# A change to a kernel

A Trainium2 kernel in raw Bass. Each change is traced through the code before it is run; then its result is given, and at the end why.

## The inputs

From the reference program:

~~~python
D_MODEL = 1024
BATCH = 1
SEQ = 256
DEPTH = 2
HEAD_DIM = 64
HEADS_PER_GROUP = 8
DILATION_GROUPS = ((128, 1), (512, 4), (2048, 16))
N_GROUPS = len(DILATION_GROUPS)
ATTN_WIDTH = N_GROUPS * HEADS_PER_GROUP * HEAD_DIM
ATTN_OUT_WIDTH = HEADS_PER_GROUP * HEAD_DIM
CONV_CH = D_MODEL
CONV_WIDTH = 31
D_FF = ((8 * D_MODEL // 3 + 255) // 256) * 256
IN_WIDTH = 3 * ATTN_WIDTH + 2 * CONV_CH + 2 * D_MODEL
ROPE_THETA = 10000.0
Q_BLOCK = 128
EPS = 1e-6
NEG = -1e30
MIX_WIDTH = D_MODEL
FOURIER_WIDTH = MIX_WIDTH // 2
N_HEADS = (MIX_WIDTH - FOURIER_WIDTH) // HEAD_DIM
N_KV_HEADS = 2
KV_GROUP = N_HEADS // N_KV_HEADS
WINDOW = 128
BLOCK = 128
D_FF_2 = 2816
CONV_WIDTH_2 = 3
Q_COLS = N_HEADS * HEAD_DIM
KV_COLS = N_KV_HEADS * HEAD_DIM
IN_COLS = FOURIER_WIDTH + Q_COLS + 2 * KV_COLS
_drawn_inputs = setup_inputs
def setup_inputs(seed=0):
    out = dict(first_inputs(seed))
    for name, value in second_inputs(seed + 1).items():
        if name != "x":
            out[name + "_2"] = value
    return out
def setup_inputs(seed=0):
    import zlib
    import numpy as np
    out = dict(_drawn_inputs(seed))
    spreads = {}
    factors = {'ffn1_norm': 3.976,
     'mix_norm': 4.738,
     'q_norm': 8.0,
     'k_norm': 8.0,
     'conv_ln_g': 3.813,
     'conv_ln_b': 3.227,
     'ffn2_norm': 4.735,
     'norm1_2': 3.7,
     'b_fourier_2': 3.787,
     'q_norm_2': 8.0,
     'k_norm_2': 8.0,
     'sink_2': 8.0,
     'g_fourier_out_2': 6.17,
     'g_attn_out_2': 5.374,
     'norm2_2': 5.554,
     'conv_b_2': 5.508}
    for name, (base, spread) in spreads.items():
        noise = np.random.default_rng([zlib.crc32(name.encode()), seed]).standard_normal(out[name].shape)
        drawn = base * np.exp(spread * noise) if base else spread * noise
        out[name] = __import__('jax').numpy.asarray(drawn.astype(out[name].dtype))
    for name, factor in factors.items():
        out[name] = (out[name] * factor).astype(out[name].dtype)
    return out
~~~

## The kernel

This version passes the check below. Parts that the changes do not touch are left out, as marked.

~~~python
import math
import numpy as np
import concourse.bass as bass
from concourse import mybir
F32 = mybir.dt.float32
F32R = mybir.dt.float32r
ALU = mybir.AluOpType
ACT = mybir.ActivationFunctionType
AX = mybir.AxisListType
P = 128
D = 1024
S = 256
KT = D // P
# ... lines 14 to 17 left out
HD = 64
HEADS = 8
GROUPS = 3
TAPS = 31
# ... lines 22 to 31 stand in the diff
V0 = QK0 + 12
GATE0 = V0 + 6
PROJ0 = GATE0 + 8
WOUT0 = PROJ0 + 12
# ... lines 36 to 47 left out
P1 = {}
P2 = {}
def _columns(table, spec):
    at = 0
# ... lines 52 to 55 left out
NP1 = _columns(P1, [("ffn1", 8), ("mix", 8), ("ffn2", 8), ("final", 8), ("glu_b", 16), ("qk_b", 24),
                    ("gate_b", 16), ("qk_g", 6), ("conv_w", 8 * TAPS), ("conv_b", 8), ("ln_g", 8),
                    ("ln_b", 8), ("proj_b", 8)])
NP2 = _columns(P2, [("norm1", 8), ("q_g", 1), ("k_g", 1), ("sink", 8), ("four_b", 4), ("four_g", 4),
# ... lines 60 to 66 stand in the diff
    return c in (B_K, B_V, B_SEQ) or B_WO0 <= c < B_FFN0
class Count:
    def __init__(self, start):
        self.n = dict(start)
        self.loops = []
        self.followed = set()
    def at(self, name, ahead=0):
        v = self.n.get(name, 0) + ahead
        for reg, per in self.loops:
            if per.get(name, 0):
                v = reg * per[name] + v
        return v
    def up(self, name, k=1):
        self.n[name] = self.n.get(name, 0) + k
        self.followed.add(name)
        return self.at(name)
    def enter(self, reg, per):
        self.loops.append((reg, per))
        before = dict(self.n), self.followed
        self.followed = set()
        return before
    def leave(self, before, times):
        _, per = self.loops.pop()
        before, outer = before
# ... lines 91 to 99 left out
PER_FFN2 = dict(_FFN_LOOP, tap0=2, conv3=2, link=2)
def _stream(chunks):
    return dict(hi=chunks, lo=chunks, pe=chunks, slot=chunks, load0=16 * chunks // 3,
                load1=16 * chunks // 3, load2=16 * chunks // 3)
def _ffns(n):
    return dict(half=n * (PAIRS - 1), up=n * JT, silu=n * JT, prod=n * JT, hidhi=n * JT, hid=n * JT, zero=n,
# ... lines 106 to 115 stand in the diff
    es=8, uhi=2, uh=2, ghi=4, g=4, fhi=2, f=2, yf=2, fsq=2, fstat=1, fstd=1, ysum=1, ystd=1, yn=1, mf=2,
    ya=2, yt=1, mixhi=4, mixh=4, tap0=JT, conv3=JT, link=1 + 2 + 1 + 1 + 2 * 3 + 16 + 16 + 1 + 1 + JT)
# ... lines 118 to 124 stand in the diff
def build(nc, d):
    sem = {n: nc.alloc_semaphore("s_" + n) for n in Semaphores.NAMES}
    load = [nc.alloc_semaphore(f"s_load{i}") for i in range(SLOTS)]
    state = {"at": -(-nc.sbuf_base // 64) * 64}
    def sb(name, shape, dt, at=None):
        size = int(np.prod(shape[1:])) * 4
        if at is None:
            at = state["at"]
            state["at"] += -(-size // 64) * 64
        return nc.alloc_sbuf_tensor_at(name, shape, dt, offset=at)
# ... lines 135 to 141 left out
    const = sb("const", [P, C["mask1"]], F32)
    eps = const[:, C["eps"]:C["eps"] + 1]
    ident_r = sb("ident_r", [P, P], F32R)
# ... lines 145 to 150 stand in the diff
    at_a = state["at"]
    qk = sb("qk", [P, 24, S], F32)
    s_hi = sb("s_hi", [P, KT, S], F32R, at_a)
    s_lo = sb("s_lo", [P, KT, S], F32R, at_a + KT * S * 4)
    at_v = state["at"]
    v_sb = sb("v", [P, 2, GROUPS * 512], F32)
# ... lines 157 to 162 left out
    at_u = state["at"]
    upad = sb("upad", [P, KT, UPW], F32)
    yt_hi = sb("yt_hi", [P, 4, S], F32R, at_u)
    yt_lo = sb("yt_lo", [P, 4, S], F32R, at_u + 4096)
    cv = sb("cv", [P, KT, S], F32)
# ... lines 168 to 173 stand in the diff
    qn = sb("qn", [P, 2, 2, S], F32)
# ... lines 175 to 180 stand in the diff
    f_hi = sb("f_hi", [P, 4, S], F32R, at_a)
    f_lo = sb("f_lo", [P, 4, S], F32R, at_a + 4096)
    qk2 = sb("qk2", [P, 5, S], F32, at_a + 8192)
# ... lines 184 to 186 left out
    g_hi = sb("g_hi", [P, 2, 2, 512], F32R, at_u)
    g_lo = sb("g_lo", [P, 2, 2, 512], F32R, at_u + 8192)
    yf = sb("yf", [P, 4, S], F32, at_u + 16384)
    mask2_in = sb("mask2_in", [P, 2 * S], F32, at_u + 16384)
    ysq = sb("ysq", [P, 4, S], F32, at_u + 20480)
    ya = sb("ya", [P, 4, S], F32, at_u + 24576)
    assert at_u + 28672 <= at_t
    bank = [nc.alloc_psum_tensor(f"bank{i}", [P, 512], F32) for i in range(8)]
    ident = const[:, C["ident"]:C["ident"] + P]
    ones = const[:, C["ones"]:C["ones"] + P]
    heads = const[:, C["heads"]:C["heads"] + P]
    rot = const[:, C["rot"]:C["rot"] + P]
    nmx, den, rden, mx, nsink, esink = (small[:, 16 * i:16 * i + 16] for i in range(6))
    def col(table, name, i=0):
        return prm[:, table[name] + i:table[name] + i + 1]
    def two(t):
        return t.rearrange("p (j s) -> p j s", j=2)
# ... lines 204 to 207 left out
    def sp_program(sp):
        cnt = Count({})
        sp.dma_start(x[:, :, :], d["x"]).then_inc(sem["xld"], 16)
        def chunk(c, src, half):
            sp.wait_ge(sem["lo"], cnt.up("lo"))
            w = CW // 2 if half else CW
            sp.dma_start(raw[:, c % SLOTS, 0:w], src[:, 0:w]).then_inc(load[c % SLOTS], 16)
        def ffn_stream(layer_reg, stream, cb, chunks):
            with sp.Fori(0, PAIRS) as i:
# ... lines 217 to 219 left out
                cnt.leave(before, PAIRS)
        with sp.Fori(0, L) as l:
            layer = cnt.enter(l, dict(lo=CHUNKS1))
# ... lines 223 to 228 stand in the diff
            cnt.leave(layer, L)
        with sp.Fori(0, L) as l:
            layer = cnt.enter(l, dict(lo=CHUNKS2))
            chunk(0, d["w2"][l * CHUNKS2], False)
            sp.dma_start(mask2_in[:, :], d["const"][:, C["mask2"]:NCONST]).then_inc(sem["bv"], 16)
# ... lines 234 to 239 left out
    def pe_program(pe):
        cnt = Count(dict(lo=SLOTS))
        mm = nc.tensor.matmul
        def mm3(out, w_hi, w_lo, a_hi, a_lo, start=False):
            mm(out, w_hi, a_hi, start=start, stop=False, skip_group_check=True)
            mm(out, w_hi, a_lo, start=False, stop=False, skip_group_check=True)
            return mm(out, w_lo, a_hi, start=False, stop=True, skip_group_check=True)
        def take(name, k=1):
            pe.wait_ge(sem[name], cnt.up(name, k))
# ... lines 249 to 259 left out
        def norm_stat(squares):
            pe.wait_ge(sem["const"], 16)
# ... lines 262 to 303 left out
        def qk_tail(i, n, width=2 * S):
            w = [2 * S] * (n - 1) + [width]
            if 1 <= i <= n:
                take("zsq")
                if i >= 2:
                    pe.wait_ge(sem["qstd"], cnt.at("qstd", i - 1))
                wi = w[i - 1]
                mm(bank[7][:, 0:wi], heads, zsq[:, 0:wi // S, :], start=True, stop=True).then_inc(sem["qstat"], 1)
            if i >= 2:
                take("qn")
                if i >= 3:
# ... lines 315 to 320 stand in the diff
                    pe.wait_ge(sem["p"], cnt.at("p", 2 * h - 1 + qt))
                width = sum(g[-1] for g in groups)
                mm(bank[2 + qt][:, 0:width], ident_r[:, :], mask_r[:, qt, 0:width], start=True, stop=False,
                   skip_group_check=True)
                at = 0
                for q, k, r, n in groups:
                    cols = slice(0, S) if n == S else slice(qt * P, (qt + 1) * P)
                    last = mm(bank[2 + qt][:, at:at + n], q[r:r + HD, qt * P:(qt + 1) * P], k[r:r + HD, cols],
                              start=False, stop=True, skip_group_check=True)
                    at += n
                last.then_inc(sem["s"], 1)
        def transposes(h, blocks):
            for qt in range(2):
                pe.wait_ge(sem["p"], cnt.at("p", 2 * h + qt + 1))
                if h >= 1:
                    pe.wait_ge(sem["ptc"], cnt.at("ptc", 2 * h - 1 + qt))
# ... lines 337 to 339 left out
                last.then_inc(sem["pt"], 1)
        def values(h, vs):
            if h >= 2:
                pe.wait_ge(sem["y"], cnt.at("y", h - 1))
            for qt in range(2):
                pe.wait_ge(sem["ptc"], cnt.at("ptc", 2 * h + qt + 1))
# ... lines 346 to 350 left out
        def heads_done():
            cnt.up("p", 16)
            cnt.up("nm", 16)
            take("ptc", 16)
            take("y", 8)
        def y_transposes():
# ... lines 357 to 361 left out
            last.then_inc(sem["yt"], 1)
        def groups1(h):
            r = HD * (h % 2)
            return [(qk[:, 4 * g + h // 2, :], qk[:, 12 + 4 * g + h // 2, :], r, S if g == 0 else P)
                    for g in range(GROUPS)]
        def values1(h):
            def vs(qt):
                def v(g, kt):
                    return v_sb[:, kt, g * 512 + h * HD:g * 512 + (h + 1) * HD]
                return [v(0, 0), v(0, 1), v(1, qt), v(2, qt)]
            return vs
        def layer1():
            ffn(0, PER_FFN1, True)
            norm_stat(sq)
            for t in range(8):
                c = GLU0 + t
# ... lines 378 to 412 stand in the diff
                    pe.wait_ge(sem["gate"], cnt.at("gate", t - 1))
                pairs(GATE0 + t, bank[t % 2], 0, KT, h_hi, h_lo, True)
                transposes(t, 4)
# ... lines 416 to 420 left out
            take("gate", 8)
            cnt.up("gate")
            for t in range(KT):
                take("conv")
                last = mm(bank[0][:, 0:S], ones, cv[:, t, :], start=(t == 0), stop=(t == KT - 1))
            last.then_inc(sem["mu"], 1)
            for p in range(4):
                take("csq")
                for j in range(2):
                    last = mm(bank[1][:, 0:S], ones, cv[:, 2 * p + j, :], start=(p + j == 0), stop=(p == 3 and j == 1))
# ... lines 431 to 544 left out
    def act_program(act):
        cnt = Count(dict(pe=SLOTS))
        fn = nc.scalar.activation
        def take(name, k=1):
            act.wait_ge(sem[name], cnt.up(name, k))
        def split(c, half=False):
            s = c % SLOTS
            w = CW // 2 if half else CW
            act.wait_ge(load[s], cnt.up(f"load{s}", 16))
            act.wait_ge(sem["pe"], cnt.up("slot"))
            fn(hi[:, s, 0:w], raw[:, s, 0:w], ACT.Copy).then_inc(sem["hi"], 1)
        def norm(h_too=True):
            for p in range(4):
                take("x")
                fn(sq[:, 2 * p:2 * p + 2, :], x[:, 2 * p:2 * p + 2, :], ACT.Square).then_inc(sem["sq"], 1)
            act.wait_ge(sem["const"], 16)
            take("stat")
            fn(std[:, 0, :], bank[7][:, 0:S], ACT.Sqrt, scale=1.0 / D, bias=eps).then_inc(sem["std"], 1)
            if h_too:
                for p in range(4):
                    take("h32")
                    fn(h_hi[:, 2 * p:2 * p + 2, :], sq[:, 2 * p:2 * p + 2, :], ACT.Copy).then_inc(sem["hhi"], 1)
        def scaled_input():
            for p in range(4):
                take("h32")
                fn(h_hi[:, 2 * p:2 * p + 2, :], sq[:, 2 * p:2 * p + 2, :], ACT.Copy).then_inc(sem["hhi"], 1)
                take("x")
                fn(xsq[:, 2 * p:2 * p + 2, :], x[:, 2 * p:2 * p + 2, :], ACT.Square).then_inc(sem["sq"], 1)
        def scaled_std():
            act.wait_ge(sem["const"], 16)
            take("stat")
            fn(std[:, 0, :], bank[7][:, 0:S], ACT.Sqrt, scale=1.0 / D, bias=eps).then_inc(sem["std"], 1)
        def silu(u, gate_of):
            fn(silu_t[:, u, :], gate_of[:, u, 0, :], ACT.Silu).then_inc(sem["silu"], 1)
# ... lines 579 to 581 left out
        def hidden(u):
            take("prod")
            fn(hid_hi[:, u, :], prod_t[:, u, :], ACT.Copy).then_inc(sem["hidhi"], 1)
# ... lines 585 to 611 left out
        def qk_step(i, n, chunk_bank, bias, width=2 * S):
            w = [2 * S] * (n - 1) + [width]
            if 1 <= i <= n:
                take("qstat")
                wi = w[i - 1]
                fn(std[:, 0:wi // S, :], two(bank[7][:, :])[:, 0:wi // S, :], ACT.Sqrt, scale=1.0 / HD,
                   bias=eps).then_inc(sem["qstd"], 1)
            if i < n:
                take("pe")
                if i >= 1:
                    take("qn")
                wi = w[i]
                for j in range(wi // S):
                    src = chunk_bank[:, j * S:(j + 1) * S]
                    if bias is None:
                        last = fn(z[:, j, :], src, ACT.Copy)
                    else:
                        last = fn(z[:, j, :], src, ACT.Identity, bias=bias(2 * i + j))
                last.then_inc(sem["z"], 1)
                take("z")
# ... lines 632 to 637 stand in the diff
                i = 2 * h + qt
                fn(p_sb[:, qt, 0:width], bank[2 + qt][:, 0:width], ACT.Exp, scale=HD ** -0.5,
                   bias=nmx[:, i:i + 1], accum_out=den[:, i:i + 1]).then_inc(sem["p"], 1)
        def pt_copies(h, blocks):
            for qt in range(2):
                take("pt")
                if h >= 1 and qt == 0:
                    take("o")
                fn(pt_sb[:, qt, 0:blocks, :], bank[4 + qt][:, 0:blocks * P].rearrange("p (b q) -> p b q", b=blocks),
                   ACT.Copy).then_inc(sem["ptc"], 1)
        def layer1():
            take("prm")
            ffn1(0)
            norm()
            for t in range(8):
                c = GLU0 + t
                split(c + 2)
                take("pe")
                if t >= 2:
                    act.wait_ge(sem["u"], cnt.at("u", t - 1))
# ... lines 658 to 671 stand in the diff
                split(GATE0 + t + 2, half_chunk_1(GATE0 + t + 2))
                exps(t, 2 * S)
                take("pe")
                for j in range(2):
                    last = fn(gate[:, 2 * t + j, :], bank[t % 2][:, j * S:(j + 1) * S], ACT.Identity,
                              bias=col(P1, "gate_b", 2 * t + j))
                last.then_inc(sem["gate"], 1)
                pt_copies(t, 4)
            take("o")
            take("conv", 8)
            take("yt")
            for b in range(2):
                fn(yt_hi[:, 2 * b:2 * b + 2, :], two(bank[4 + b][:, :]), ACT.Copy).then_inc(sem["ythi"], 1)
            take("gate", 8)
            fn(gate[:, :, :], gate[:, :, :], ACT.Sigmoid).then_inc(sem["gate"], 1)
            cnt.up("gate")
            for p in range(4):
                take("cc", 2)
                fn(cv[:, 2 * p:2 * p + 2, :], sq[:, 2 * p:2 * p + 2, :], ACT.Square).then_inc(sem["csq"], 1)
            take("cvar")
            fn(std[:, 0, :], bank[1][:, 0:S], ACT.Sqrt, scale=1.0 / D, bias=eps).then_inc(sem["cstd"], 1)
            for p in range(4):
                take("cn")
                for j in range(2):
                    t = 2 * p + j
                    last = fn(cv[:, t, :], sq[:, t, :], ACT.Silu, scale=col(P1, "ln_g", t), bias=col(P1, "ln_b", t))
                last.then_inc(sem["cs"], 1)
            for p in range(4):
                take("cs")
                fn(s_hi[:, 2 * p:2 * p + 2, :], cv[:, 2 * p:2 * p + 2, :], ACT.Copy).then_inc(sem["cshi"], 1)
            for p in range(4):
# ... lines 703 to 707 left out
                fn(h_hi[:, 2 * p:2 * p + 2, :], sq[:, 2 * p:2 * p + 2, :], ACT.Copy).then_inc(sem["mixhi"], 1)
# ... lines 709 to 734 left out
                def at(u):
                    return lambda q: prm[:, bass.ds(i * 16 + (P2["conv"] + 16 + 8 * u + q), 1)]
# ... lines 737 to 751 left out
        def high_part(out, full, name):
            return fn(out, full, ACT.Copy).then_inc(sem[name], 1)
        def layer2():
# ... lines 755 to 767 left out
            for t in range(8):
# ... lines 769 to 774 left out
                if t % 2 == 0:
                    take("pe")
                    for b in range(2):
                        src = bank[b][:, :]
# ... lines 779 to 782 left out
                        else:
                            for j in range(2):
                                m = 2 * b + j
                                last = fn(yf[:, m, :], src[:, j * S:(j + 1) * S], ACT.Identity,
                                          bias=col(P2, "four_b", m))
# ... lines 788 to 790 left out
            for b in range(2):
                take("yf")
                fn(ysq[:, 2 * b:2 * b + 2, :], yf[:, 2 * b:2 * b + 2, :], ACT.Square).then_inc(sem["fsq"], 1)
# ... lines 794 to 798 left out
            fn(small[:, 92:94], small[:, 90:92], ACT.Sqrt, scale=1.0 / 512, bias=eps).then_inc(sem["ystd"], 1)
            take("fstat")
            fn(std[:, 0, :], bank[7][:, 0:S], ACT.Sqrt, scale=1.0 / 512, bias=eps).then_inc(sem["fstd"], 1)
# ... lines 802 to 804 left out
            take("yt")
            for b in range(2):
                for j in range(2):
                    last = fn(ya[:, 2 * b + j, :], bank[4 + b][:, j * S:(j + 1) * S], ACT.Identity,
                              scale=col(P2, "attn_g", 2 * b + j))
# ... lines 810 to 817 left out
        act.dma_start(prm_all[:, :], d["prm"]).then_inc(sem["prmld"], 16)
        act.dma_start(const[:, :], d["const"][:, 0:C["mask1"]]).then_inc(sem["const"], 16)
# ... lines 820 to 827 left out
            before = cnt.enter(l, PER_LAYER2)
            layer2()
            cnt.leave(before, L)
# ... lines 831 to 836 stand in the diff
            return start["pe"] + (c + 1)
        def link(ins):
            ins.then_inc(sem["link"], 1)
            v.wait_ge(sem["link"], cnt.up("link"))
        def split(c, half=False):
            s = c % SLOTS
            w = CW // 2 if half else CW
            take("hi")
            v.tensor_tensor(lo[:, s, 0:w], raw[:, s, 0:w], hi[:, s, 0:w].bitcast(F32), ALU.subtract)\
                .then_inc(sem["lo"], 1)
        def low_part(out, full, high, name):
            return v.tensor_tensor(out, full, high.bitcast(F32), ALU.subtract).then_inc(sem[name], 1)
        def norm(table, gain, final=False):
            take("std")
            link(v.reciprocal(rstd[:, 0, :], std[:, 0, :]))
            for p in range(4):
                for j in range(2):
                    t = 2 * p + j
                    last = v.scalar_tensor_tensor((x if final else sq)[:, t, :], x[:, t, :], col(table, gain, t),
                                                  rstd[:, 0, :], ALU.mult, ALU.mult)
# ... lines 857 to 874 left out
        def up(u, c, out):
            v.wait_ge(sem["pe"], c)
            v.tensor_tensor(out, two(bank[u][:, :]), rstd[:, :, :], ALU.mult).then_inc(sem["up"], 1)
        def product(u, value_of):
            take("silu")
            v.tensor_tensor(prod_t[:, u, :], silu_t[:, u, :], value_of[:, u, 1, :], ALU.mult).then_inc(sem["prod"], 1)
# ... lines 881 to 887 left out
        def add_to_x(b, p, factor):
            v.scalar_tensor_tensor(x[:, 2 * p:2 * p + 2, :], two(bank[b][:, :]), factor,
                                   x[:, 2 * p:2 * p + 2, :], ALU.mult, ALU.add).then_inc(sem["x"], 1)
# ... lines 891 to 930 left out
        def qk_step(i, n, dst, gains, cos, sin, width=2 * S):
            w = [2 * S] * (n - 1) + [width]
            if 1 <= i <= n:
                take("qstd")
                nt = w[i - 1] // S
                out = qn[:, (i + 1) % 2, 0:nt, :]
                link(v.reciprocal(out, std[:, 0:nt, :]))
                v.scalar_tensor_tensor(out, z[:, 0:nt, :], gains(i - 1), out, ALU.mult, ALU.mult)\
                    .then_inc(sem["qn"], 1)
            if i >= 2:
                nt = w[i - 2] // S
                take("rot")
                for j in range(nt):
                    v.tensor_tensor(t1[:, j, :], qn[:, i % 2, j, :], cos, ALU.mult)
                    last = v.tensor_tensor(t2[:, j, :], bank[6][:, j * S:(j + 1) * S], sin, ALU.mult)
# ... lines 946 to 951 stand in the diff
                i = 2 * h + qt
                link(v.reduce_max(mx[:, i:i + 1], bank[2 + qt][:, 0:width], AX.X))
                if sink is None:
                    ins = v.tensor_scalar(nmx[:, i:i + 1], mx[:, i:i + 1], -(HD ** -0.5), None, ALU.mult)
                else:
                    ins = v.tensor_scalar(nmx[:, i:i + 1], mx[:, i:i + 1], -(HD ** -0.5), sink, ALU.mult, ALU.min)
                ins.then_inc(sem["nm"], 1)
        def head_out(h, sink=False):
            take("o")
            i = 2 * h
            if sink:
                take("es")
                link(v.tensor_tensor(den[:, i:i + 2], den[:, i:i + 2], esink[:, i:i + 2], ALU.add))
            link(v.reciprocal(rden[:, i:i + 2], den[:, i:i + 2]))
            for qt in range(2):
# ... lines 967 to 974 stand in the diff
                        t = 2 * q + j
                        src = upad[:, t, k:k + S]
                        w = col(P1, "conv_w", t * TAPS + k)
                        if k == 0:
                            ins = v.tensor_scalar(cv[:, t, :], src, w, col(P1, "conv_b", t), ALU.mult, ALU.add)
                        else:
                            v.wait_ge(sem["link"], before[j])
                            ins = v.scalar_tensor_tensor(cv[:, t, :], src, w, cv[:, t, :], ALU.mult, ALU.add)
                        if k < TAPS - 1:
                            ins.then_inc(sem["link"], 1)
                            before[j] = cnt.up("link")
                        else:
                            ins.then_inc(sem["conv"], 1)
                        yield
        def layer1(l):
            start["pe"] = cnt.at("pe")
# ... lines 991 to 1005 stand in the diff
                take("sig")
# ... lines 1007 to 1043 stand in the diff
                take("ythi")
                low_part(yt_lo[:, 2 * b:2 * b + 2, :], two(bank[4 + b][:, :]), yt_hi[:, 2 * b:2 * b + 2, :], "yth")
            take("mu")
            for t in range(KT):
                v.scalar_tensor_tensor(evens_first(sq[:, t, :]), natural(bank[0][:, 0:S]), -1.0 / D,
                                       natural(cv[:, t, :]), ALU.mult, ALU.add).then_inc(sem["cc"], 1)
            take("cstd")
            link(v.reciprocal(rstd[:, 0, :], std[:, 0, :]))
            for p in range(4):
                for j in range(2):
                    last = v.tensor_tensor(sq[:, 2 * p + j, :], sq[:, 2 * p + j, :], rstd[:, 0, :], ALU.mult)
# ... lines 1055 to 1058 left out
            take("gate", 9)
            for p in range(4):
# ... lines 1061 to 1064 left out
                v.tensor_tensor(t1[:, :, :], two(a[:, :]), gate[:, 2 * p:2 * p + 2, :], ALU.mult)
                for j in range(2):
                    last = v.scalar_tensor_tensor(t2[:, j, :], b[:, j * S:(j + 1) * S], col(P1, "proj_b", 2 * p + j),
                                                  gate[:, 8 + 2 * p + j, :], ALU.add, ALU.mult)
                link(last)
                v.tensor_tensor(sq[:, 2 * p:2 * p + 2, :], t1[:, :, :], t2[:, :, :], ALU.add).then_inc(sem["mix"], 1)
                take("mixhi")
                low_part(h_lo[:, 2 * p:2 * p + 2, :], sq[:, 2 * p:2 * p + 2, :], h_hi[:, 2 * p:2 * p + 2, :], "mixh")
            for m in range(KT):
                split(WOUT0 + m + 2, half_chunk_1(WOUT0 + m + 2))
                if m % 2:
                    v.wait_ge(sem["pe"], pe_after(WOUT0 + m))
                    p = m // 2
                    v.scalar_tensor_tensor(x[:, 2 * p:2 * p + 2, :], two(bank[OUT_BANKS[p]][:, :]), 1.0,
                                           x[:, 2 * p:2 * p + 2, :], ALU.mult, ALU.add).then_inc(sem["x"], 1)
# ... lines 1080 to 1110 left out
                def at(u):
                    return lambda q: prm[:, bass.ds(i * 16 + (P2["conv"] + 16 + 8 * u + q), 1)]
# ... lines 1113 to 1127 left out
        def layer2(l):
            start["pe"] = cnt.at("pe")
            v.wait_ge(sem["x"], cnt.at("x", 4))
            v.tensor_copy(prm[:, 0:NP2], prm_all[:, bass.ds(l * NP2 + L * NP1, NP2)]).then_inc(sem["prm"], 1)
# ... lines 1132 to 1136 left out
            v.tensor_copy(mask_r[:, :, 0:S], two(mask2_in[:, :])).then_inc(sem["mask"], 1)
# ... lines 1138 to 1177 left out
            for b in range(4):
                take("mixhi")
                src = yf if b < 2 else ya
                low_part(h_lo[:, 2 * b:2 * b + 2, :], src[:, 2 * (b % 2):2 * (b % 2) + 2, :],
                         h_hi[:, 2 * b:2 * b + 2, :], "mixh")
            for m in range(KT):
                split(B_WO0 + m + 2, half_chunk_2(B_WO0 + m + 2))
                if m % 2:
                    v.wait_ge(sem["pe"], pe_after(B_WO0 + m))
                    p = m // 2
                    v.scalar_tensor_tensor(x[:, 2 * p:2 * p + 2, :], two(bank[OUT_BANKS[p]][:, :]), 1.0,
                                           x[:, 2 * p:2 * p + 2, :], ALU.mult, ALU.add).then_inc(sem["x"], 1)
# ... lines 1190 to 1210 left out
    with nc.Block() as block:
        @block.sync
        def _(sp):
            sp_program(sp)
            sp.wait_ge(sem["x"], 4 + L * (PER_LAYER1["x"] + PER_LAYER2["x"]))
            sp.dma_start(d["out"], x[:, :, :]).then_inc(sem["out"], 16)
            sp.wait_ge(sem["out"], 16)
        @block.tensor
        def _(pe):
            pe_program(pe)
        @block.scalar
        def _(act):
            act_program(act)
        @block.vector
        def _(v):
# ... lines 1226 to 1247 left out
def _constants():
    c = np.zeros((P, NCONST), np.float32)
    i = np.arange(P)
    c[:, C["ident"]:C["ident"] + P] = np.eye(P)
    c[:, C["ones"]:C["ones"] + P] = 1
    c[:, C["heads"]:C["heads"] + P] = (i[:, None] // HD == i[None, :] // HD)
    rot = np.zeros((P, P), np.float32)
    for m in range(P):
        low = m % HD < HD // 2
        rot[m + HD // 2 if low else m - HD // 2, m] = -1 if low else 1
    c[:, C["rot"]:C["rot"] + P] = rot
    inv = (np.float32(10000.0) ** (-np.arange(0, HD, 2, dtype=np.float32) / np.float32(HD))).astype(np.float32)
    ang = (np.arange(S, dtype=np.float32)[:, None] * inv[None, :]).astype(np.float32)
    cos, sin = np.cos(ang).T[i % (HD // 2)], np.sin(ang).T[i % (HD // 2)]
    order = _order1()
    c[:, C["cos1"]:C["cos1"] + S], c[:, C["sin1"]:C["sin1"] + S] = cos[:, order], sin[:, order]
    c[:, C["cos2"]:C["cos2"] + S], c[:, C["sin2"]:C["sin2"] + S] = cos, sin
    for qt in range(2):
        q = order[qt * P:(qt + 1) * P][:, None]
        own = order[qt * P:(qt + 1) * P][None, :]
        valid = [np.abs(q - order[None, :]) <= 64]
        for dil, w_sub in ((4, 64), (16, 64)):
            valid.append(((q - own) % dil == 0) & (np.abs(q - own) // dil <= w_sub))
        at = C["mask1"] + qt * 2 * S
        c[:, at:at + 2 * S] = np.where(np.concatenate(valid, axis=1), 0, NEG)
        q = (qt * P + i)[:, None]
# ... lines 1274 to 1280 stand in the diff
    return (np.cos(a) / math.sqrt(n)).astype(np.float32), (np.sin(a) / math.sqrt(n)).astype(np.float32)
def _layout(i):
    w1, bv, prm = [], [], []
    for l in range(L):
        ch = _ffn_chunks(i["ffn1_w_up"][l], i["ffn1_w_down"][l], True)
        w = i["w_in"][l]
        aw = GROUPS * 512
# ... lines 1288 to 1292 left out
        for g in range(GROUPS):
# ... lines 1294 to 1307 left out
        prm += [_feature_major(i[n][l]) for n in ("ffn1_norm", "mix_norm", "ffn2_norm", "final_norm")]
        prm += [_feature_major(b[3 * aw:3 * aw + 2 * D]), _feature_major(b[0:2 * aw]), _feature_major(b[3 * aw + 2 * D:]),
                gains, i["conv_w"][l].reshape(TAPS, KT, P).transpose(2, 1, 0).reshape(P, KT * TAPS)]
        prm += [_feature_major(i[n][l]) for n in ("conv_b", "conv_ln_g", "conv_ln_b", "b_conv_proj")]
# ... lines 1312 to 1314 left out
    for l in range(L):
        w = i["w_in_2"][l]
        u, q, k, v = w[:, 0:512], w[:, 512:1024], w[:, 1024:1152], w[:, 1152:1280]
        q = q.reshape(D, 2, 4, HD).transpose(0, 2, 1, 3).reshape(D, 512)
# ... lines 1319 to 1321 left out
        ch.append(_chunk([m[st * P:(st + 1) * P] for st in range(2) for m in (cos_s, -sin_s)]))
# ... lines 1323 to 1328 left out
        taps = np.concatenate([cw, cb[None]]).reshape(4, 2, JT, P).transpose(3, 2, 1, 0).reshape(P, JT * 8)
        prm += [_feature_major(i["norm1_2"][l]), np.tile(i["q_norm_2"][l], 2)[:, None],
                np.tile(i["k_norm_2"][l], 2)[:, None], np.broadcast_to(i["sink_2"][l], (P, HEADS)),
                _feature_major(i["b_fourier_2"][l]), _feature_major(i["g_fourier_out_2"][l]),
# ... lines 1333 to 1339 stand in the diff
    arrays = {k: np.ascontiguousarray(a) for k, a in _layout({k: np.asarray(a) for k, a in inputs.items()}).items()}
    nc = _bacc.Bacc("TRN2", target_bir_lowering=False, num_devices=1)
    d = {k: nc.dram_tensor("in_" + k, a.shape, F32, kind="ExternalInput").ap() for k, a in arrays.items()}
    d["out"] = nc.dram_tensor("out_x", (P, KT, S), F32, kind="ExternalOutput").ap()
# ... lines 1344 to 1346 left out
    return np.ascontiguousarray(got.transpose(2, 1, 0).reshape(1, S, D))
~~~

## The check

Each version is built for the chip and then run in the instruction-level simulator with its race detector on. The run must end, and the outputs must be finite and agree with the reference within bounds. A version can fail by a data race, a semaphore race, a deadlock, NaN or inf, wrong values, a read of memory that it has not written, or a refusal by the build. The simulator fills memory that was never written with NaN and refuses most reads of bytes that still belong to an earlier tile. The race detector takes semaphore waits and drains, with what follows from them, as order. Queue order serves between TensorE's matmuls and transposes, except in the row-tile case below; on another engine it does not order a compute instruction's write after an earlier compute instruction's read, whatever the distance. It also counts as data races, when nothing orders them, two engines on one PSUM bank and 32-partition quadrant, reads included; two matmuls from different row tiles of one tiling mode into one bank and quadrant; and two Pool instructions in which different Q7 cores both read or both write the same 16 partitions, the cores being counted from each operand's start partition. A wait on an engine's compute instruction covers its earlier compute instructions. Most reads of SBUF or PSUM bytes last written under another tensor's name are refused, padding included.

## Change 1, to the kernel above

~~~diff
--- before.py
+++ after.py
@@ -22,10 +22,13 @@
 HALF = TAPS // 2
 EPS = 1e-6
 NEG = -1e30
+TAPS_GLU, TAPS_QK, TAPS_V, TAPS_HEAD = 5, 5, 5, 14
 SLOTS = 3
 CW = 16 * P
 UPW = 2 * HALF + S
 OUT_BANKS = (6, 0, 1, 2)
+QK_CHUNKS = 6
+ROWS = 4 * QK_CHUNKS
 FFN_CHUNKS = JT + PAIRS
 GLU0 = FFN_CHUNKS
 QK0 = GLU0 + 8
@@ -60,7 +63,15 @@
                     ("attn_g", 4), ("norm2", 8), ("conv", JT * 8)])
 C = {}
 NCONST = _columns(C, [("ident", P), ("ones", P), ("heads", P), ("rot", P), ("cos1", S), ("sin1", S),
-                      ("cos2", S), ("sin2", S), ("eps", 1), ("mask1", 4 * S), ("mask2", 2 * S)])
+                      ("cos2", S), ("sin2", S), ("eps", 1),
+                      ("sums", 2 * ROWS - 2), ("mask1", 4 * S), ("mask2", 2 * S)])
+V_BANKS = ((4, 2), (0, 1), (4, 2))
+def spread_at(i):
+    if 8 <= i < 8 + QK_CHUNKS:
+        return [i - 8]
+    if 14 <= i < 17:
+        return [QK_CHUNKS + 2 * (i - 14), QK_CHUNKS + 2 * (i - 14) + 1]
+    return []
 def half_chunk_1(c):
     return PROJ0 <= c < FFN2_0
 def half_chunk_2(c):
@@ -106,10 +117,10 @@
                 dpair=3 * n)
 PER_LAYER1 = dict(
     _stream(CHUNKS1), **_ffns(2), x=16, sq=16, stat=4, std=4, h32=12, hhi=12, h=12, prm=1,
-    bv=32, mask=1, sig=8, u=8, z=12, zsq=12, qstat=12, qstd=12, qn=12, rot=12, qk=12, v=3, gate=9,
+    bv=48, mask=1, sig=8, u=8, z=12, qstat=12, qstd=2, qrstd=2, qbc=12, rot=12, rope=12, qk=12, bg=1, v=3, gate=9,
     s=16, nm=16, p=16, pt=16, ptc=16, o=8, y=8, yt=1, ythi=2, yth=2,
     conv=8, mu=1, cc=8, csq=4, cvar=1, cstd=1, cn=4, cs=4, cshi=4, csh=4, mix=4, mixhi=4, mixh=4,
-    link=2 + 4 + KT * (TAPS - 1) + 2 * 12 + 16 + 8 + 1 + 4)
+    link=2 + 4 + KT * (TAPS - 1) + 12 + 16 + 8 + 1 + 4)
 PER_LAYER2 = dict(
     _stream(CHUNKS2), **_ffns(1), x=8, sq=8, stat=2, std=2, h32=8, hhi=8, h=8, prm=1,
     bv=16, mask=1, z=3, zsq=3, qstat=3, qstd=3, qn=3, rot=3, qk=3, v=1, s=16, nm=16, p=16, pt=16, ptc=16, o=8, y=8,
@@ -118,7 +129,7 @@
 class Semaphores:
     NAMES = ("const", "prmld", "xld", "bv", "hi", "lo", "pe", "x", "sq", "stat", "std", "h32", "hhi", "h",
              "prm", "zero", "silu", "prod", "hidhi", "hid", "half", "sig", "u", "z", "zsq", "qstat",
-             "qstd", "qn", "rot", "qk", "v", "gate", "s", "nm", "p", "pt", "ptc", "o", "y", "yt",
+             "qstd", "qrstd", "qbc", "bg", "qn", "rot", "rope", "qk", "v", "gate", "s", "nm", "p", "pt", "ptc", "o", "y", "yt",
              "ythi", "yth", "conv", "mu", "cc", "csq", "cvar", "cstd", "cn", "cs", "cshi", "csh",
              "mix", "mixhi", "mixh", "link", "out", "nat", "up", "tap0", "dpair", "mask", "conv3", "es", "uhi", "uh", "ghi", "g",
              "fhi", "f", "yf", "fsq", "fstat", "fstd", "ysum", "ystd", "yn", "mf", "ya")
@@ -145,6 +156,7 @@
     mask_r = sb("mask_r", [P, 2, 2 * S], F32R)
     prm_all = sb("prm_all", [P, L * (NP1 + NP2)], F32)
     prm = sb("prm", [P, max(NP1, NP2)], F32)
+    qk_bg = sb("qk_bg", [P, 2 * ROWS // 2], F32)
     std = sb("std", [P, 2, S], F32)
     rstd = sb("rstd", [P, 2, S], F32)
     small = sb("small", [P, 96], F32)
@@ -168,6 +180,7 @@
     gate = sb("gate", [P, 16, S], F32)
     bv = sb("bv", [P, GROUPS * 512], F32, at_u + (KT * UPW + KT * S) * 4)
     mask_in = sb("mask_in", [P, 4 * S], F32, at_u + (KT * UPW + KT * S) * 4 + 6144)
+    spread = sb("spread", [ROWS, ROWS * HD], F32, at_u + (KT * UPW + KT * S) * 4 + 10240)
     at_t = state["at"]
     z = sb("z", [P, 2, S], F32)
     zsq = sb("zsq", [P, 2, S], F32)
@@ -175,6 +188,8 @@
     y_sb = sb("y_sb", [P, 2, 512], F32, state["at"])
     t1 = sb("t1", [P, 2, S], F32)
     t2 = sb("t2", [P, 2, S], F32)
+    zg = sb("zg", [P, 3, 2, S], F32, at_t)
+    zgsq = sb("zgsq", [P, 2, S], F32, at_t + 6144)
     p_sb = sb("p_sb", [P, 2, 2 * S], F32, at_t)
     pt_sb = sb("pt_sb", [P, 2, 4, P], F32, at_t + 4096)
     sgm = sb("sgm", [P, 2, S], F32, at_t)
@@ -223,6 +238,7 @@
             ffn_stream(l, d["w1"], 0, CHUNKS1)
             sp.dma_start(bv[:, :], d["bv"][l]).then_inc(sem["bv"], 16)
             sp.dma_start(mask_in[:, :], d["const"][:, C["mask1"]:C["mask2"]]).then_inc(sem["bv"], 16)
+            sp.dma_start(spread[:, :], d["spread"]).then_inc(sem["bv"], 16)
             for c in range(GLU0, FFN2_0):
                 chunk(c, d["w1"][l * CHUNKS1 + c], half_chunk_1(c))
             ffn_stream(l, d["w1"], FFN2_0, CHUNKS1)
@@ -315,6 +331,30 @@
                     pe.wait_ge(sem["qk"], cnt.at("qk", i - 2))
                 wi = w[i - 2]
                 mm(bank[6][:, 0:wi], rot, qn[:, i % 2, 0:wi // S, :], start=True, stop=True).then_inc(sem["rot"], 1)
+        def qk_tail1(i):
+            if 1 <= i <= 2 * QK_CHUNKS:
+                take("z")
+                m = (i - 1) % QK_CHUNKS
+                if i - 1 == QK_CHUNKS:
+                    pe.wait_ge(sem["qstd"], cnt.at("qstd", 1))
+                for j in range(2):
+                    w = C["sums"] + ROWS - 2 - 2 * (2 * m + j)
+                    last = mm(bank[7][0:ROWS, 0:S], const[:, w:w + ROWS], zgsq[:, j, :], start=(m + j == 0),
+                              stop=(m == QK_CHUNKS - 1 and j == 1), skip_group_check=True)
+                last.then_inc(sem["qstat"], 1)
+                if i >= 2:
+                    take("rope")
+                mm(bank[6][:, :], rot, zg[:, (i - 1) % 3, :, :], start=True, stop=True).then_inc(sem["rot"], 1)
+            for c in spread_at(i):
+                if c % QK_CHUNKS == 0:
+                    take("qrstd")
+                if c >= 2:
+                    take("qk")
+                for j in range(2):
+                    t = 2 * (c % QK_CHUNKS) + j
+                    last = mm(bank[3 + 2 * (c % 2)][:, j * S:(j + 1) * S], spread[:, t * P:(t + 1) * P],
+                              rstd[0:ROWS, c // QK_CHUNKS, :], start=True, stop=True)
+                last.then_inc(sem["qbc"], 1)
         def score(h, groups):
             for qt in range(2):
                 if h >= 1:
@@ -378,35 +418,32 @@
                 if t >= 3:
                     pe.wait_ge(sem["u"], cnt.at("u", t - 2))
                 pairs(c, bank[c % 3], 0, KT, h_hi, h_lo, True, ready="h" if t == 0 else None)
+            pe.wait_ge(sem["bv"], cnt.up("bv", 48))
             for i in range(12):
                 c = QK0 + i
                 if i < 3:
                     pe.wait_ge(sem["u"], cnt.at("u", 6 + i))
-                else:
-                    pe.wait_ge(sem["z"], cnt.at("z", i - 2))
                 pairs(c, bank[c % 3], 0, KT, h_hi, h_lo, True)
-                qk_tail(i, 12)
+                qk_tail1(i)
             cnt.up("u", 8)
-            v_banks = [(3, 4), (5, 2), (0, 1)]
             for j in range(6):
                 c, g = V0 + j, j // 2
-                if j == 2:
-                    take("z", 12)
                 take("lo")
                 for k in range(4):
                     kt = 4 * (j % 2) + k
                     for st in range(2):
-                        out = bank[v_banks[g][st]][:, :]
+                        if j == 4 and k == 0 and st == 0:
+                            take("v")
+                        out = bank[V_BANKS[g][st]][:, :]
                         a_hi, a_lo = (t[:, kt, st * P:(st + 1) * P] for t in (h_hi, h_lo))
                         w_hi, w_lo = (t[:, c % SLOTS, k * 512:(k + 1) * 512] for t in (hi, lo))
                         last = mm3(out, a_hi, a_lo, w_hi, w_lo, start=(kt == 0))
                 last.then_inc(sem["pe"], 1)
-                if j < 2:
-                    qk_tail(12 + j, 12)
-            take("qk", 12)
+                qk_tail1(12 + j)
+            take("rope")
+            take("qk", 2)
             take("mask")
-            cnt.up("qstd", 12)
-            take("v", 3)
+            take("v", 2)
             score(0, groups1(0))
             for t in range(8):
                 if t >= 2:
@@ -632,6 +669,26 @@
                 fn(zsq[:, 0:wi // S, :], z[:, 0:wi // S, :], ACT.Square).then_inc(sem["zsq"], 1)
             if i == n:
                 take("qn")
+        def qk_step1(i):
+            if i in (QK_CHUNKS + 1, 2 * QK_CHUNKS + 1):
+                act.wait_ge(sem["qstat"], cnt.at("qstat", 1))
+                cnt.up("qstat")
+                fn(std[0:ROWS, 0, :], bank[7][0:ROWS, 0:S], ACT.Sqrt, scale=1.0 / HD, bias=eps[0:ROWS])\
+                    .then_inc(sem["qstd"], 1)
+            take("pe")
+            if i < 2 * QK_CHUNKS:
+                src = bank[(QK0 + i) % 3]
+                if i >= 3:
+                    take("rope")
+                for j in range(2):
+                    t = 2 * i + j
+                    fn(zg[:, i % 3, j, :], src[:, j * S:(j + 1) * S], ACT.Identity, scale=col(P1, "qk_g", i // 2),
+                       bias=qk_bg[:, t:t + 1])
+                if i % QK_CHUNKS:
+                    take("qstat")
+                for j in range(2):
+                    last = fn(zgsq[:, j, :], src[:, j * S:(j + 1) * S], ACT.Square, bias=col(P1, "qk_b", 2 * i + j))
+                last.then_inc(sem["z"], 1)
         def exps(h, width):
             for qt in range(2):
                 take("nm")
@@ -658,14 +715,11 @@
                 fn(sgm[:, t % 2, :], bank[c % 3][:, S:2 * S], ACT.Sigmoid, bias=col(P1, "glu_b", 8 + t))\
                     .then_inc(sem["sig"], 1)
             take("u", 8)
-            for i in range(12):
+            take("bg")
+            for i in range(2 * QK_CHUNKS + 6):
                 split(QK0 + i + 2)
-                qk_step(i, 12, bank[(QK0 + i) % 3], lambda t: col(P1, "qk_b", t))
-            for j in range(6):
-                split(V0 + j + 2)
-                if j == 0:
-                    qk_step(12, 12, None, None)
-                take("pe")
+                qk_step1(i)
+            take("rope", 3)
             take("v", 3)
             take("qk", 12)
             for t in range(8):
@@ -831,6 +885,7 @@
     def dve_program(v):
         cnt = Count(dict(pe=SLOTS))
         start = {}
+        roped = {}
         def take(name, k=1):
             v.wait_ge(sem[name], cnt.up(name, k))
         def pe_after(c):
@@ -946,6 +1001,16 @@
                 link(last)
                 t = 2 * (i - 2)
                 v.tensor_tensor(dst[:, t:t + nt, :], t1[:, 0:nt, :], t2[:, 0:nt, :], ALU.add).then_inc(sem["qk"], 1)
+        def rope1(i, cos, sin):
+            take("rot")
+            v.tensor_tensor(t1[:, :, :], zg[:, i % 3, :, :], cos, ALU.mult)
+            link(v.tensor_tensor(t2[:, :, :], two(bank[6][:, :]), sin, ALU.mult))
+            v.tensor_tensor(qk[:, 2 * i:2 * i + 2, :], t1[:, :, :], t2[:, :, :], ALU.add).then_inc(sem["rope"], 1)
+        def qk_scale(c):
+            take("qbc")
+            v.wait_ge(sem["rope"], roped["rope"] + c + 1)
+            t = qk[:, 2 * c:2 * c + 2, :]
+            v.tensor_tensor(t, two(bank[3 + 2 * (c % 2)][:, :]), t, ALU.mult).then_inc(sem["qk"], 1)
         def row_max(h, width, sink=None):
             for qt in range(2):
                 take("s")
@@ -967,8 +1032,9 @@
                 last = v.tensor_scalar(y_sb[:, qt, h * HD:(h + 1) * HD], bank[6 + h % 2][:, qt * HD:(qt + 1) * HD],
                                        rden[:, i + qt:i + qt + 1], None, ALU.mult)
             last.then_inc(sem["y"], 1)
-        def conv_taps():
+        def conv_taps(u_done):
             for q in range(4):
+                v.wait_ge(sem["u"], u_done + (2 * q + 2))
                 before = [None, None]
                 for k in range(TAPS):
                     for j in range(2):
@@ -991,15 +1057,26 @@
             v.wait_ge(sem["x"], cnt.at("x", 4))
             v.tensor_copy(prm[:, 0:NP1], prm_all[:, bass.ds(l * NP1, NP1)]).then_inc(sem["prm"], 1)
             take("prm")
+            for g in range(2 * GROUPS):
+                last = v.tensor_scalar(qk_bg[:, 4 * g:4 * g + 4], prm[:, P1["qk_b"] + 4 * g:P1["qk_b"] + 4 * g + 4],
+                                       col(P1, "qk_g", g), None, ALU.mult)
+            last.then_inc(sem["bg"], 1)
+            roped["rope"] = cnt.at("rope")
             ffn1(0, "ffn1")
             norm(P1, "mix")
             cnt.up("x", 4)
             v.wait_ge(sem["const"], 16)
-            take("bv", 32)
+            take("bv", 48)
             v.tensor_copy(ident_r[:, :], ident)
             v.tensor_copy(mask_r[:, :, :].rearrange("p a b -> p (a b)"), mask_in[:, :]).then_inc(sem["mask"], 1)
             v.memset(upad[:, :, 0:HALF], 0.0)
             v.memset(upad[:, :, HALF + S:UPW], 0.0)
+            u_done = cnt.at("u")
+            cnt.up("u", 8)
+            conv = conv_taps(u_done)
+            def some_taps(n):
+                for _ in range(n):
+                    next(conv, None)
             for t in range(8):
                 c = GLU0 + t
                 split(c + 2)
@@ -1007,37 +1084,40 @@
                 v.scalar_tensor_tensor(natural(upad[:, t, HALF:HALF + S]), evens_first(bank[c % 3][:, 0:S]),
                                        col(P1, "glu_b", t), evens_first(sgm[:, t % 2, :]), ALU.add, ALU.mult)\
                     .then_inc(sem["u"], 1)
-            take("u", 8)
-            conv = conv_taps()
-            def some_taps(n):
-                for _ in range(n):
-                    next(conv, None)
+                if t >= 2:
+                    some_taps(TAPS_GLU)
             c1, s1 = const[:, C["cos1"]:C["cos1"] + S], const[:, C["sin1"]:C["sin1"] + S]
+            c1, s1 = (t.unsqueeze(1).broadcast_to([P, 2, S]) for t in (c1, s1))
             def qk_at(i):
-                qk_step(i, 12, qk, lambda i: col(P1, "qk_g", i // 2), c1, s1)
+                if 2 <= i < 2 * QK_CHUNKS + 2:
+                    rope1(i - 2, c1, s1)
+                if i in (QK_CHUNKS + 1, 2 * QK_CHUNKS + 1):
+                    take("qstd")
+                    v.reciprocal(rstd[0:ROWS, i // (2 * QK_CHUNKS), :], std[0:ROWS, 0, :]).then_inc(sem["qrstd"], 1)
+                for c in spread_at(i - 1):
+                    qk_scale(c)
             for i in range(12):
                 split(QK0 + i + 2)
                 qk_at(i)
-                some_taps(7)
+                some_taps(TAPS_QK)
             for j in range(6):
                 split(V0 + j + 2)
-                if j < 2:
-                    qk_at(12 + j)
+                qk_at(12 + j)
                 if j % 2:
                     v.wait_ge(sem["pe"], pe_after(V0 + j))
                     g = j // 2
                     for st in range(2):
-                        b = [(3, 4), (5, 2), (0, 1)][g][st]
+                        b = V_BANKS[g][st]
                         last = v.tensor_tensor(v_sb[:, st, g * 512:(g + 1) * 512], bank[b][:, :],
                                                bv[:, g * 512:(g + 1) * 512], ALU.add)
                     last.then_inc(sem["v"], 1)
-                some_taps(11)
+                some_taps(TAPS_V)
             for t in range(8):
                 row_max(t, 2 * S)
                 split(GATE0 + t + 2, half_chunk_1(GATE0 + t + 2))
                 if t:
                     head_out(t - 1)
-                some_taps(14)
+                some_taps(TAPS_HEAD)
             head_out(7)
             some_taps(8 * TAPS)
             for b in range(2):
@@ -1274,7 +1354,10 @@
         at = C["mask2"] + qt * S
         c[:, at:at + S] = np.where(np.abs(q - np.arange(S)[None, :]) <= 128, 0, NEG)
     c[:, C["eps"]] = EPS
+    c[:, C["sums"] + ROWS - 2:C["sums"] + ROWS] = (i[:, None] // HD == np.arange(2)[None, :])
     return c
+def _spread():
+    return np.repeat(np.eye(ROWS, dtype=np.float32), HD, axis=1)
 def _dft(n):
     k = np.outer(np.arange(n), np.arange(n)) % n
     a = 2 * np.pi * k / n
@@ -1333,7 +1416,7 @@
                 _feature_major(i["g_attn_out_2"][l]), _feature_major(i["norm2_2"][l]), taps]
     x = i["x"][0][_order1()].T.reshape(KT, P, S).transpose(1, 0, 2)
     return dict(x=x, w1=np.stack(w1), w2=np.stack(w2), bv=np.stack(bv), prm=np.concatenate(prm, axis=1),
-                const=_constants())
+                const=_constants(), spread=_spread())
 def kernel(**inputs):
     import concourse.bacc as _bacc
     from concourse.bass_utils import run_bass_kernel_spmd as _run
~~~

### Trace

1. The hunks in order.
 - Constants: tap budgets 5, 5, 5, 14; `QK_CHUNKS` 6; `ROWS` 24.
 - `C` gains "sums" (46 columns) before mask1, so `const` widens by 184 bytes; `V_BANKS`, `spread_at`.
 - `PER_LAYER1`: bv 48; zsq and qn gone; qstd 2, qrstd 2, qbc 12, rope 12, bg 1; link loses 12. New names enter `NAMES`.
 - Buffers: `qk_bg` [128,24]; `spread` [24,1536] at the cv/gate region plus 10240; `zg` at at_t (6144 B), `zgsq` at at_t+6144 (2048 B).
 - SP: a third load on bv.
 - PE: `qk_tail1`, the layer1 loops. ACT: `qk_step1`. DVE: `rope1`, `qk_scale`, the conv interleave, `qk_bg`.
 - Host: sums columns, `_spread`.

2. Space and overlays. `spread` takes 1536*4 = 6144 bytes, ending at offset 16384 past the gate start; `gate` is 16*256*4 = 16384. It fits exactly. at_t: z 2048, zsq 2048, qn 4096, then t1. `zg` covers z, zsq and half of qn; `zgsq` at 6144..8192 covers the other half of qn. So t1, t2 are not covered, and y_sb is placed at `state["at"]` as t1/t2. Growth is about 280 bytes per partition; the total cannot be formed from the printed lines.

3. Sums matrix. Columns 46, 47 are ROWS-2 = 22, 23 of "sums". The window for tile tt = 2m+j starts at 22-2tt; row-columns 2tt and 2tt+1 then hit 22, 23. For tt = 11 the start is 0, and 24 columns end at 23; for tt = 0 it is 22..45, within 46. Each lhsT is [128,24], output [24,256] in `bank[7][0:ROWS, 0:S]`. Correct: row 2t+half is the sum of squares over that half. Do the accumulated rows span q (m 0..5), tiles 0..11, 24 rows? Yes. `spread[:, t*P:(t+1)*P]` with eye repeated 64: row r covers columns 64r..64r+63, so tile t has rows 2t, 2t+1. Right.

4. Gains. zg = g*src + g*b, with `qk_bg` = b*g: gain index t//4 = i//2 for t = 2i+j. Rotation mixes d with d±32 after the gain, as the old code did after gain and rstd; rstd is constant per head and token, so it commutes with the rotation. cos and sin broadcast to [P,2,S] match zg's [P,2,S]. Values agree.

5. QK loop, banks 0 to 2. PE chunk i writes bank (QK0+i)%3. The old wait `z(i-2)` went. Who covers the read of chunk i-3 by ACT? `qk_tail1(i-1)` does `take("z")`, reaching z = i-1, before chunk i: i = 3 after tail(2) has z = 2, covering chunks 0 and 1. Chunk 0 used that bank, so z >= 1 suffices. z increments on the last Square, which follows the Identity reads of the same bank; a wait covers earlier ones of that engine. Closed.

6. V banks. j = 0, 1 use banks 4, 2 (g = 0), j = 2, 3 banks 0, 1, j = 4, 5 banks 4, 2. The last QK chunks: GLU0 = FFN_CHUNKS, QK0 = GLU0+8, so the residue is unknown, but all three banks must be free. tail(11) takes z = 11; tail(12), called at j = 0 after its pairs, takes z = 12. Bank 2 at j = 0 needs the last chunk on bank 2 read. If QK0+11 is 2 mod 3, z = 12 is missing at j = 0. JT = D_FF/128 = 22 (D_FF = (2730+255)//256*256 = 2816) and PAIRS is half of JT = 11, if the pair groups two; FFN_CHUNKS = 33, GLU0 = 33, QK0 = 41. Chunk i sits in (41+i)%3: i = 11 gives 52%3 = 1; i = 10 gives 0; i = 9 gives 2. So bank 2's last chunk is 9, needing z >= 10, held after tail(11). Banks 0 and 1 at j = 2 need z 12, taken in tail(12). PAIRS = 11 is inferred from the `half` count PAIRS-1 and `dpair`; its definition is left out, though load counts of chunks//3 agree: 33+8+12+6+8+12+33 = 112 plus unseen chunks.

7. Bank 4 at j = 0 and at j = 4: `take("v")` before j = 4 covers the DVE read of banks 4 and 2 for g = 0. Bank 4 before j = 0 was used in the FFN, whose reads precede the norm. Bank 3 and bank 5 serve qbc: c even uses 3, odd 5. Writes of c >= 2 take qk = c-1, which covers c-2's read.

8. Order of bank 7. q sums: tails 1..6, last i = 6, incrementing qstat. At tail 7 `wait qstd >= 1` precedes the new start. ACT reads bank 7 at step 7 after waiting. Does PE tail 7 wait on ACT step 7? ACT's step 7 does the Sqrt before its `take("pe")`, so Sqrt needs qstat 6 only. `act.wait_ge(sem["qstat"], cnt.at("qstat", 1))`: takes in steps i = 1..5 give five, at 7 the sixth. In step 6, i%6 = 0, so no take; zgsq at step 6 is written without its own qstat wait. Is zgsq's reader, tail 6's sums for chunk 5, done? Step 6 does `take("rope")` for i >= 3: steps 3..6 reach rope 4, i.e. chunk 3. `take("pe")` at step 6 is chunk QK0+6 done, and PE issues chunk 6 before tail 6, which holds the sums for chunk 5. So nothing on ACT's side waits for tail 6's reads of `zgsq` at step 6.

9. Can tail 6 precede it by another path? PE order: chunk 6's pairs (increment pe), then tail(6): take z = 6 and matmuls reading zgsq (chunk 5's squares), qstat 6. ACT step 6: pe for chunk 6 satisfied, `split(QK0+8)` first, which waits for `slot` = pe of an earlier chunk, so it gives nothing later than chunk 6. Then rope 4, Identity x2, and at i = 6 `if i % QK_CHUNKS` is false, skipping the wait, and Square writes `zgsq`. DVE's rope for chunk 3 depends on rot 4, from tail 4. Nothing names qstat 6.

10. Recheck the index: does the skipped take belong to chunk 6? At step i, takes needed: chunk i-1's sums, i.e. qstat i. Step 1 takes 1, ..., step 5 takes 5, step 6 needs 6 and takes none; the sixth comes at step 7 with the Sqrt. Could `at("qstat", 1)` have been placed at step 6? The condition is `i in (QK_CHUNKS + 1, ...)` = 7 and 13. So step 6 writes `zgsq[:, 0, :]` while PE may be reading it. The next steps: step 7 wait 6 then take 7 at i = 7 (7%6 = 1). Consistent counts: 5+1+5+1 = 12.

11. Is the race real in the detector's terms? Write after read across engines needs a wait; PE's `take("z")` orders chunk 5's write before the read only. The semaphore hi/lo chain: PE chunk 6's pe increment is attached to its last matmul, before tail 6's. ACT's split(QK0+8) waits pe for chunk QK0+5, older still. `hi`, `lo` likewise. So the ACT Square of chunk 6 against the PE read of chunk 5 in `zgsq` is unordered, and could even corrupt the sum.

12. Remaining places. zg ring of three: step i takes rope i-2, so chunk i-3's reads by DVE are done and, through rot, PE's. Bank 6: tail i takes rope i-1. `spread` lies under gate; gate's first write follows the qbc matmuls via qk 12. p_sb over zg follows rope and qk takes. The reload of `spread` in layer 2 follows a lo wait far later. `rstd[0:ROWS, 1]` and slot 0 are separate, and DVE waits qstd. `rope1` rewrites t1 and t2 without a wait after its own sum's read; the next `rope1` takes rot, and that rot follows PE's `take("rope")`, which orders it.

13. Deadlock: DVE `qk_scale` at qk_at(9) handles c = 0 after PE's tail 8; PE c = 2 at tail 10 takes qk 1, produced at qk_at(9). No cycle. conv_taps waits u 2 at t = 2, already met.

14. Ranking: one certain gap, the missing `qstat` wait at step 6 guarding `zgsq`, unordered on any schedule the detector inspects; no build, hang or value fault precedes it on the printed lines. The forecast is a data race on `zgsq`, with the unprinted `pairs` body as the remaining doubt.

Verdict before the run: it fails with a data race (chance of passing: 13 in 100).

### Result

The version failed with a data race.

~~~text
RaceCondition: Single-core race (core 0)
WRITE(zgsq_90) without proper synchronization with prior op READ(zgsq_90) which is PE instruction #2336, but this WRITE is only synchronized with PE instructions through #2335.
Prior Instruction I-2156 :  PE Matmult wait:S[s_z]>=R[PE_tmp_1341] out=[dt.float32@bank7_set:[[512, 24], [1, 256]]] in=[dt.float32@zgsq_90_set:[[512, 128], [1, 256]], dt.float32@const_56_set+1539:[[1583, 128], [1, 24]]] start_tensor_calc=False stop_tensor_calc=False tile_size=(128, 32) tile_position=(0, 0) 
Current Instruction I-6097 : ACT Activation out=[dt.float32@zgsq_90_set:[[512, 128], [1, 256]]] in=[dt.float32@bank2_set:[[512, 128], [1, 256]], dt.float32@prm_60_set+60:[[374, 128], [1, 1]], 1, 0] func=ActivationFunctionType.Square 
~~~

## Trying a fix

Steps 8 to 11 found this. ACT I-6097 reads `bank2` and prm+60, which is step 6's first Square; PE I-2156, #2336, reads const+1539, the m = 5, j = 0 window of tail 6. Step 6 must wait for `qstat` 6 without shifting the later counts.

~~~diff
--- before.py
+++ after.py
@@ -687,4 +687,6 @@
                 if i % QK_CHUNKS:
                     take("qstat")
+                elif i:
+                    act.wait_ge(sem["qstat"], cnt.at("qstat", 1))
                 for j in range(2):
                     last = fn(zgsq[:, j, :], src[:, j * S:(j + 1) * S], ACT.Square, bias=col(P1, "qk_b", 2 * i + j))
~~~

ACT has counted five `qstat` at step 6, so the new wait asks for the sixth, which follows both reads of `zgsq` in tail 6. That tail needs only z 6 and rope 5, so no cycle forms. Step 7 still counts the sixth, and the total stays 12. No space changes. The main risk is a second fault hidden behind this one, such as `spread` over a buffer in left-out lines; the printed waits argue against it. Chance of passing: 84 in 100.

The patched version passed the check.

The run confirms that the wait for `qstat` 6 closes the race and that the counts and the rest hold in the simulator; the patched version was not run on a chip. The patch cures the fault and keeps the whole change. It gives up the overlap of tail 6's sums with the Squares of chunk 6. The forecast's doubt about `spread` rested on left-out lines; the run reported no such fault. The printed code shows no other place to mend.

## Why change 1 failed

The deciding rule comes from the message and the check: a write on another engine must be ordered after the earlier read, by a wait or a drain or by what follows from them. PE's `take("z")` orders only write before read. Before the change, `qk_step` took `qstat` at every step from 1 to n, before it refilled `zsq`.

The Trainium skill's architecture page says engines synchronize only through semaphores and calls unsynced access to one memory a real hazard, so a chip could get wrong sums; not run.

The trace in hindsight. The forecast was right. Steps 8 to 10 decided it. Step 3 misnames the columns: "sums" has only columns 0 to 45, and the two that hold the head pattern are 22 and 23, not 46 and 47; its window arithmetic uses 22 and 23 and holds. One check was left unfinished: the trace's step 6 says "load counts of chunks//3 agree" but stops at 112, which three does not divide; the eight chunks from `WOUT0` in `for m in range(KT):` bring it to 120, which three divides, so the count fits PAIRS = 11 without proving it. The message puts chunk 6 in bank 2, as 47 mod 3 gives, and that residue is all the step's bank argument needs. Step 7's earlier use of bank 4 and step 9's slot rule rested partly on left-out lines. The body of `pairs` stays unprinted, but the bound #2335 fits the trace's reading, and the patched version passed with every other place as the change left it.

To carry over. When a single buffer is refilled each step and read by another engine, list for every step the wait, direct or through other engines' waits, that covers the previous read, above all at the step where a modulo condition skips the wait and a later branch takes it instead.
